# A change to a kernel

A Trainium2 kernel in raw Bass. Each change is traced through the code before it is run; then its result is given, and at the end why.

## The inputs

From the reference program:

~~~python
D_MODEL = 1024
BATCH = 1
SEQ = 256
DEPTH = 1
DEC_BATCH = 1
DEC_SEQ = 64
PAST_LEN = 512
CHUNK = 64
N_META = 16
H_R = 8
HEAD_R = 64
D_R = H_R * HEAD_R
LORA_W = 64
LORA_A = 64
LORA_G = 128
RWKV_IN = 3 * D_R + LORA_W + LORA_A + LORA_G
RWKV_SPLITS = (D_R, 2 * D_R, 3 * D_R, 3 * D_R + LORA_W, 3 * D_R + LORA_W + LORA_A)
LNX_EPS = 64e-5
H_F = 8
HEAD_F = 64
D_F = H_F * HEAD_F
FOX_IN = 3 * D_F + H_F
Q_BLOCK = 128
D_IN = RWKV_IN + FOX_IN
D_MIX = D_R + D_F
N_KEYS = 128
N_EXPERTS = N_KEYS * N_KEYS
PEER_HEADS = 8
PEER_TOPK = 16
D_KEY = 256
D_KEY_HALF = D_KEY // 2
PEER_BLOCK = 256
ALPHA = (2.0 * DEPTH) ** 0.25
BETA = (8.0 * DEPTH) ** -0.25
LN_EPS = 1e-5
kernel_name = 'rwkv7_fox_peer_streaming_step'
~~~

The reference program's inputs, by name, type and shape:

~~~text
x_prompt: float32 [1, 256, 1024]
x_sample: float32 [1, 64, 1024]
state_rwkv_shift: float32 [1, 1, 1, 1792]
state_rwkv_wkv: float32 [1, 1, 8, 64, 64]
cache_fox_k: float32 [1, 1, 512, 8, 64]
cache_fox_v: float32 [1, 1, 512, 8, 64]
cache_fox_logf: float32 [1, 1, 512, 8]
meta_tokens: float32 [16, 1024]
ln_in_g: float32 [1024]
ln_in_b: float32 [1024]
w_in: float32 [1, 1024, 3336]
rwkv_mix: float32 [1, 1792]
rwkv_w0: float32 [1, 512]
rwkv_w2: float32 [1, 64, 512]
rwkv_a0: float32 [1, 512]
rwkv_a2: float32 [1, 64, 512]
rwkv_g2: float32 [1, 128, 512]
rwkv_k_k: float32 [1, 512]
rwkv_k_a: float32 [1, 512]
rwkv_r_k: float32 [1, 8, 64]
rwkv_lnx_g: float32 [1, 512]
rwkv_lnx_b: float32 [1, 512]
fox_b_f: float32 [1, 8]
fox_norm_g: float32 [1, 512]
w_out: float32 [1, 1024, 1024]
ln1_g: float32 [1, 1024]
ln1_b: float32 [1, 1024]
peer_w_q: float32 [1, 1024, 2048]
peer_keys1: float32 [1, 128, 128]
peer_keys2: float32 [1, 128, 128]
peer_u: float32 [1, 16384, 1024]
peer_v: float32 [1, 16384, 1024]
ln2_g: float32 [1, 1024]
ln2_b: float32 [1, 1024]
~~~

## The kernel

This version passes the check below. Parts that the changes do not touch are left out, as marked.

~~~python
from contextlib import ExitStack
import numpy as np
import concourse.bass as bass
from concourse import mybir
ALU = mybir.AluOpType
ACT = mybir.ActivationFunctionType
AX_X = mybir.AxisListType.X
F32 = mybir.dt.float32
F32R = mybir.dt.float32r
U32 = mybir.dt.uint32
P = 128
D = 1024
KT = D // P
N_META, SEQ, DEC, PAST = 16, 256, 64, 512
TP = N_META + SEQ
T = TP + DEC
H, HD = 8, 64
NJ = H * HD // P
RW_TILES = 14
CH = 64
PADP = -(-TP // CH) * CH
TC = PADP + DEC
NG = TC // P
QB = 104
# ... lines 25 to 31 stand in the diff
XQ = 4
PH = 8
ALPHA = 2.0 ** 0.25
LN_EPS = 1e-5
LNX_EPS = 64e-5
# ... lines 37 to 40 left out
GIT = 12
NGR = T // 4
OH_SLOTS, GRID_BANKS = 4, 6
# ... lines 44 to 55 left out
I_K = V_ITEMS
I_Q = I_K + K_ITEMS
# ... lines 58 to 64 left out
UNITS = (PROMPT_UNITS[:12] + [("s", 0, 0), ("s", 1, 0)] + PROMPT_UNITS[12:18] + [("s", 2, 0), ("s", 3, 0)]
# ... lines 66 to 68 left out
def taken(f):
    act = FILL[f][0] in "GVF"
    return act, sum((x[0] in "GVF") == act for x in FILL[:f + 1])
# ... lines 72 to 86 left out
def unit_shape(u):
# ... lines 88 to 90 left out
    rows = min(QB, TP - QB * b)
    tiles = [(QB * i, min(QB, TP - QB * i)) for i in range(b + 1)]
    return rows, sum(n for _, n in tiles), tiles
def build(nc, xT, cols, wbig, wf, w2a2, g2, keysT, ckT, cv, clf, s0T, uT, vE,
          yT, wkvo, ko, vpo, vso, lfo, sho):
    ctx = ExitStack()
    with ctx:
# ... lines 98 to 105 left out
            def put(self, name, shape, dt=F32):
                n = int(np.prod(shape[1:])) * 4
                n = -(-n // 32) * 32
                t = at(name, shape, self.pos, dt)
                self.pos += n
                assert self.pos <= self.end, (name, self.pos - self.end)
                return t
# ... lines 113 to 153 left out
        pos = routing.put("pos", [P, 16], U32)
# ... lines 155 to 169 left out
        ones2 = last.put("ones2", [P, P])
        XF = last.put("XF", [P, KT, T])
        SQF = last.put("SQF", [P, KT, T])
        SDF = last.put("SDF", [P, T])
        m = Region(BASE, TAIL)
# ... lines 175 to 182 stand in the diff
        ones8_at = m.pos
        ones8 = m.put("ones8", [H, KEYS])
        w2s_at = m.pos
        w2s = m.put("w2s", [P, NJ * P])
        g2s = m.put("g2s", [P, NJ * P])
        wfl = at("wfl", [P, KT * H], m.pos, F32R)
# ... lines 189 to 197 left out
        DL = m.put("DL", [P, NJ, TC // CH])
        att_at = m.pos
# ... lines 200 to 206 left out
        pr = m.put("pr", [P, 2, KEYS])
        pt = m.put("pt", [P, 2, 5 * P])
        st = m.put("st", [P, 2, 4])
        att_end = m.pos
# ... lines 211 to 222 stand in the diff
        kN = g.put("kN", [P, H, HD])
# ... lines 224 to 229 stand in the diff
        o = Region(att_at + 2 * PH * T * 4, att_end)
        X1 = o.put("X1", [P, KT, T])
        SQ1 = o.put("SQ1", [P, KT, T])
        assert o.pos <= g.pos - 2 * KT * T * 4
        wring_at = m.pos
# ... lines 235 to 238 left out
        Zs = at("Zs", [P, 2, NJ, HD], m.pos)
        pb = m.put("pb", [P, 3, TC + 1])
        BH = [m.put("BH0", [P, TC]), m.put("BH1", [P, TC]), at("BH2", [P, TC], w2s_at), at("BH3", [P, TC], ones8_at)]
# ... lines 242 to 248 left out
        AR = r2.put("AR", [P, 2, NJ, TC])
        LS = r2.put("LS", [P, NJ, TC])
        PS = ctx.enter_context(nc.psum_tensor("PS", [P, 8, 512], F32))
# ... lines 252 to 267 left out
        s_fill, s_fill_act, s_fill_dve = (sem(x) for x in ("s_fill", "s_fill_act", "s_fill_dve"))
        s_nat, s_natev, s_A, s_Aev, s_tt, s_tn, s_tnev, s_nm, s_lx, s_xs, s_ly, s_up = (
            sem(x) for x in ("s_nat", "s_natev", "s_A", "s_Aev", "s_tt", "s_tn", "s_tnev", "s_nm", "s_lx", "s_xs",
                             "s_ly", "s_up"))
        s_akv, s_akvev, s_w1, s_w1ev, s_y1, s_y1ev, s_z, s_zev, s_ya, s_yaev, s_ms, s_stt, s_y, s_yev = (
            sem(x) for x in ("s_akv", "s_akvev", "s_w1", "s_w1ev", "s_y1", "s_y1ev", "s_z", "s_zev", "s_ya", "s_yaev",
                             "s_ms", "s_stt", "s_y", "s_yev"))
# ... lines 275 to 289 left out
        def col(name, k=0, n=1, rows=P):
            c = COLS[name] + k
            return colv[0:rows, c:c + n]
        def over(ap2, n):
            return ap2.unsqueeze(1).to_broadcast([ap2.shape[0], n, ap2.shape[1]])
# ... lines 295 to 298 left out
        def head(h):
            return h // 2, HD * (h % 2)
        def scaled(k, n, c):
            return c if isinstance(k, int) else k * n + c
# ... lines 303 to 308 stand in the diff
            sp.dma_start(colv[:], cols).then_inc(s_cols, 16)
            for q in range(XQ):
                ks = slice(KT // XQ * q, KT // XQ * (q + 1))
                sp.dma_start(xin[:, ks, :], xT[:, ks, :]).then_inc(s_x[q], 16)
# ... lines 313 to 344 left out
            for i in range(I_WO, N_ITEMS):
                load(i)
                if i == I_WO + RAWS - 1:
                    sp.wait_ge(s_stt, 6)
# ... lines 349 to 370 left out
        def _(pool):
            n = [0]
            def own(ins):
                n[0] += 1
                ins.then_inc(s_pool, 1)
                pool.wait_ge(s_pool, n[0])
            def select(t, pattern, op, base, cm, fill):
                own(nc.gpsimd.affine_select(out=t, in_=t, pattern=pattern, compare_op=op, fill=fill, base=base,
                                            channel_multiplier=cm))
            nc.gpsimd.memset(ones[:], 1.0 / D).then_inc(s_onesg, 1)
            own(nc.gpsimd.memset(ident[:], 0.0))
            select(ident[:], [[-1, P]], ALU.not_equal, 0, 1, 1.0)
            own(nc.gpsimd.memset(blk[:], 0.0))
# ... lines 384 to 401 stand in the diff
            own(nc.gpsimd.memset(amask[:], 0.0))
            select(amask[:], [[-1, P]], ALU.is_ge, 0, 1, NEG)
            own(nc.gpsimd.memset(keep[:], 1.0))
            own(nc.gpsimd.memset(keep[:, 0:TC:CH], 0.0))
            own(nc.gpsimd.memset(ones8[:], 1.0))
            own(nc.gpsimd.memset(qx[HD:KX, :, :], 0.0))
            select(qx[HD:KX, :, :], [[-1, H], [0, T]], ALU.not_equal, 0, 1, 1.0)
# ... lines 409 to 414 left out
            for dst, src in ((kx[HD:KX, :, 0:TP], lf[:, 3, 0:TP]), (kx[HD:KX, :, TP:T], lfs[:, 1, PAST:KEYS]),
                             (ckx[HD:KX, :, :], lfs[:, 1, 0:PAST])):
                nc.gpsimd.tensor_scalar(dst, over(src, H), -1.0, 0.0, ALU.mult, ALU.add).then_inc(s_negc, 1)
# ... lines 418 to 432 left out
            for gi in range(NG):
                for l in range(1, 6):
                    for hf in range(2):
                        if l == 1:
# ... lines 437 to 443 stand in the diff
            wlo_of(I_WO + 1)
            def lo(c, q):
                pool.wait_ge(s_hhi2, c + 1)
                cols_ = slice(256 * (q % 2), 256 * (q % 2) + 256)
# ... lines 448 to 453 left out
            select(identb[:], [[-1, P]], ALU.not_equal, 0, 1, 1.0)
            own(nc.gpsimd.iota(iotak[:], pattern=[[1, NK]], base=0, channel_multiplier=0,
                               allow_small_or_imprecise_dtypes=True))
            own(nc.gpsimd.iota(iota16[:], pattern=[[0, 16], [1, 16]], base=0, channel_multiplier=0,
# ... lines 458 to 465 left out
            k = slice(0, KT // 2)
            nc.gpsimd.tensor_tensor(H1s[:, k, :], H1h[:, k, :].bitcast(F32), H1l[:, k, :].bitcast(F32),
                                    ALU.add).then_inc(s_h1s, 1)
            def grids(k, q):
                g_ = q if by_dve(q) else q - 3
                if by_dve(q):
                    pool.wait_ge(s_oh, scaled(k, GIT, q + 1))
                    tok = bass.ds(scaled(k, 4 * GIT, 4 * q), 4)
                    nc.gpsimd.tensor_tensor(oh[q % OH_SLOTS][:, 1, :, :], oh[q % OH_SLOTS][:, 1, :, :], along(pairg[:, tok], NK),
                                            ALU.mult).then_inc(s_ohb_pool, 1)
                elif g_ >= 0 or not isinstance(k, int):
                    weigh(scaled(k, per(g_), before(g_) + 1), before(g_) % 2, scaled(k, 4 * GIT, 4 * g_))
            def weigh(n, slot, t0):
                pool.wait_ge(s_gev, n)
                w = W[:, :, bass.ds(t0, 4)].rearrange("p e t -> p t e")
                nc.gpsimd.tensor_tensor(w, gridv[:, slot, :].rearrange("p (t e) -> p t e", e=NI), w,
                                        ALU.mult).then_inc(s_w_pool, 1)
# ... lines 483 to 494 left out
        def _(act):
            n = [0]
            def own(ins):
                n[0] += 1
                ins.then_inc(s_act, 1)
                act.wait_ge(s_act, n[0])
            def A(out, in_, f, **kw):
                return nc.scalar.activation(out, in_, f, **kw)
# ... lines 503 to 509 left out
            def whi_of(i):
# ... lines 511 to 513 left out
                A(whi[i % HIS][:], raw[i % RAWS][:], ACT.Copy).then_inc(s_whi, 1)
            def evacuate(i):
                if i < V_ITEMS:
                    if i == V_ITEMS - 1:
                        act.wait_ge(s_item, V_ITEMS)
                        for b in range(NQB):
                            A(vp[0:QB, b, :], PS[0:QB, 4 + b, :], ACT.Copy).then_inc(s_vev, 1)
                        A(vs[HD:P, 4, :], PS[HD:P, 3 + NQB, :], ACT.Copy).then_inc(s_vev, 1)
# ... lines 522 to 524 left out
                if i < I_RW:
                    dst, j, scale = (kx, i - I_K, 1.0) if i < I_Q else (qx, i - I_Q, HD ** -0.5)
                    A(dst[0:HD, 2 * j, :], b[0:HD, 0:T], ACT.Copy, scale=scale)
                    A(dst[0:HD, 2 * j + 1, :], b[HD:P, 0:T], ACT.Copy, scale=scale).then_inc(s_pev, 1)
# ... lines 529 to 536 left out
                A(s[:, PADP + 1:TC + 1], b[:, TP:T], ACT.Copy).then_inc(s_pev, 1)
            def attention(s):
                if s < NU:
                    rows, keys, _ = unit_shape(UNITS[s])
# ... lines 541 to 544 left out
                    A(pr[0:rows, s % 2, 0:keys], flat(PS, 512 * b, keys)[0:rows], ACT.Exp,
                      bias=st[0:rows, s % 2, 1:2], accum_out=st[0:rows, s % 2, 2:3]).then_inc(s_exp, 1)
                if 1 <= s <= NU:
                    u = s - 1
                    rows, _, tiles = unit_shape(UNITS[u])
# ... lines 550 to 562 left out
                if s >= 2:
# ... lines 564 to 566 left out
                    if kind == "s":
                        A(oT[:, a, TP:T], PS[:, 6 + u % 2, 0:DEC], ACT.Copy).then_inc(s_oev, 1)
                    else:
                        rows = unit_shape(UNITS[u])[0]
                        j, o_ = head(a)
                        A(oT[o_:o_ + HD, j, QB * qb:QB * qb + rows], PS[o_:o_ + HD, 6 + u % 2, 0:rows],
                          ACT.Copy).then_inc(s_oev, 1)
# ... lines 574 to 577 left out
            A(wfh[:], wfs[:], ACT.Copy).then_inc(s_wfh, 1)
            for j in range(KT):
                act.wait_ge(s_ln, j + 1)
                A(hTh[:, j, :], hT[:, j, :], ACT.Copy).then_inc(s_hhi, 1)
# ... lines 582 to 588 left out
            def channels(r):
# ... lines 590 to 592 left out
                if r == 2:
                    act.wait_ge(s_xm, 2)
                    A(xm[:, 13, :], xm[:, 13, :], ACT.Sigmoid).then_inc(s_tanh, 1)
                    for j in range(NJ):
                        act.wait_ge(s_lora, 2 * j + 1)
                        A(AR[:, 0, j, :], PS[:, 6, 0:TC], ACT.Sigmoid, bias=col("w0", j)).then_inc(s_loev, 1)
                        act.wait_ge(s_lora, 2 * j + 2)
                        A(AA[:, j, :], PS[:, 7, 0:TC], ACT.Sigmoid, bias=col("a0", j)).then_inc(s_loev, 1)
                if 3 <= r < 3 + NJ:
# ... lines 602 to 605 left out
                    A(BH[j][:], xm[:, NJ + j, :], ACT.Square, scale=col("k_k", j)).then_inc(s_kksq, 1)
                if r == 4:
                    act.wait_ge(s_ls, 1)
                    A(AR[:, 1, :, :], LS[:], ACT.Exp, scale=CDEC).then_inc(s_d, 1)
                if r == 5:
                    act.wait_ge(s_lprev, 1)
                    A(AR[:, 0, :, :], AR[:, 0, :, :], ACT.Exp, scale=CDEC).then_inc(s_dprev, 1)
                if r == 6:
                    A(LS[:], LS[:], ACT.Exp, scale=-CDEC).then_inc(s_dprev, 1)
                if r == 8:
                    act.wait_ge(s_rn, NJ)
                    for j in range(NJ):
                        A(BH[j][:], BH[j][:], ACT.Sqrt).then_inc(s_kkrt, 1)
# ... lines 619 to 629 left out
            def fill(f):
                kind, x = kind_of(f - 1)
                if kind == "M":
                    act.wait_ge(s_fill_dve, taken(f - 1)[1])
                    A(GSQ[:], AR[:, 0, :, P * x:P * x + P], ACT.Square).then_inc(s_gsq, 1)
                if kind == "F":
                    act.wait_ge(s_fn, x + 1)
                    A(MXh[:, x, :], oT[:, x, :], ACT.Copy).then_inc(s_mxh, 1)
                kind, x = kind_of(f - 2)
                if kind == "V":
                    act.wait_ge(s_gy, x + 1)
                    A(MXh[:, NJ:KT, P * x:P * x + P], AR[:, 0, :, P * x:P * x + P], ACT.Copy).then_inc(s_mxh, 1)
# ... lines 642 to 645 left out
                if kind == "G":
                    A(xm[:, NJ + x, :], b[:, 0:TC], ACT.Copy).then_inc(s_fill_act, 1)
                if kind == "V":
                    A(GSD[:].rearrange("p j t -> p (j t)"), b, ACT.Sqrt, bias=LNX_EPS).then_inc(s_fill_act, 1)
                if kind == "F":
                    A(FSQ[:, x, :], b[:, 0:T], ACT.Sqrt, bias=1e-6).then_inc(s_fill_act, 1)
            act.wait_ge(s_oev, NU)
            act.wait_ge(s_out, 16 * (NQB + 4))
            for gi in range(NG):
                for k, dst in enumerate((vN, bN, kN, AX)):
                    act.wait_ge(s_nat, 4 * gi + k + 1)
                    if k == 0 and gi:
                        act.wait_ge(s_ya, gi)
                    src = PS[:, 6 + k % 2, :].rearrange("p (h c) -> p h c", c=HD)
# ... lines 660 to 667 stand in the diff
                if gi == 0:
                    A(FSQ[:], oT[:], ACT.Square).then_inc(s_osq, 1)
                for l in range(1, 6):
                    for hf in range(2):
# ... lines 672 to 686 stand in the diff
            act.wait_ge(s_gc, 1)
            A(GSQ[:], AR[:, 0, :, P * (NG - 1):TC], ACT.Square).then_inc(s_gsq, 1)
            act.wait_ge(s_fill, len(FILL) + 2)
            A(GSD[:].rearrange("p j t -> p (j t)"), PS[:, 7, :], ACT.Sqrt, bias=LNX_EPS).then_inc(s_fill_act, 1)
            act.wait_ge(s_gy, NG)
            for a, z, w in chunk_tokens(NG - 1):
                ins = A(MXh[:, NJ:KT, z:z + w], AR[:, 0, :, a:a + w], ACT.Copy)
# ... lines 694 to 699 left out
            for j in range(KT):
                act.wait_ge(s_ln, KT + j + 1)
                A(H1h[:, j, :], X1[:, j, :], ACT.Copy).then_inc(s_h1h, 1)
            def quarter(c, q, load):
# ... lines 704 to 707 left out
                A(hhiq[q % 4][:], hraw[q // 2 % 4][:, 256 * (q % 2):256 * (q % 2) + 256], ACT.Copy).then_inc(s_hhi2, 1)
            for i in range(I_WQ, N_ITEMS):
                if i > I_WQ:
# ... lines 711 to 713 left out
                    A(QT[:, q, :], PS[:, (i - 1) % 2, 0:T], ACT.Copy).then_inc(s_qev, 1)
            act.wait_ge(s_item, N_ITEMS)
            A(QT[:, 2 * PH - 1, :], PS[:, (N_ITEMS - 1) % 2, 0:T], ACT.Copy).then_inc(s_qev, 1)
            for c in range(4):
                quarter(c, c, 16)
            for k in range(12):
                act.wait_ge(s_scp, k + 1)
                A(scores[:, 512 * k:512 * k + 512], PS[:, 2 + k % 2, :], ACT.Copy).then_inc(s_scev, 1)
# ... lines 722 to 747 left out
            def gates(k, q):
                act.wait_ge(s_oh, scaled(k, GIT, q + 1))
                for x in range(4):
                    o_ = oh[q % OH_SLOTS][:, 1, x, :]
# ... lines 752 to 754 left out
            def fetch(k, g_):
# ... lines 756 to 758 left out
                A(gridv[:, before(g_) % 2, :], PS[:, 2 + g_ % GRID_BANKS, :], ACT.Copy).then_inc(s_gev, 1)
# ... lines 760 to 772 left out
            def down(e, s, load):
                if not isinstance(e, int) or e >= 2:
                    act.wait_ge(s_down, e * 2 - 2)
                A(Wh[s][:], W[:, bass.ds(e, 1), :].rearrange("p a t -> p (a t)"), ACT.Copy).then_inc(s_wh, 1)
                for b in range(2):
# ... lines 778 to 780 left out
                    A(hhv[2 * s + b][:], hraw[2 * s + b][:], ACT.Copy).then_inc(s_vhi, 1)
# ... lines 782 to 793 left out
        def _(pe):
            mm = nc.tensor.matmul
# ... lines 796 to 839 left out
            def scores_of(s):
                kind, a, qb = UNITS[s]
                rows, keys, tiles = unit_shape(UNITS[s])
# ... lines 843 to 852 left out
                for e in range(2):
                    h, o_ = 2 * a + e, HD * e
# ... lines 855 to 858 left out
            def transposes_of(u):
                kind = UNITS[u][0]
                rows, _, tiles = unit_shape(UNITS[u])
# ... lines 862 to 871 left out
            def values_of(u):
                kind, a, qb = UNITS[u]
                rows, _, tiles = unit_shape(UNITS[u])
# ... lines 875 to 881 left out
                for e in range(2 if kind == "s" else 1):
                    h = 2 * a + e if kind == "s" else a
                    o_ = head(h)[1]
# ... lines 885 to 924 left out
            def within(r):
                if 4 <= r < 4 + NJ:
# ... lines 927 to 929 left out
                    mm(PS[:, 7, 0:TC], blk[:], BH[j][:], start=True, stop=True).then_inc(s_n2, 1)
# ... lines 931 to 950 left out
            def fill(f):
                if f >= 2:
                    by_act, n = taken(f - 2)
                    pe.wait_ge(s_fill_act if by_act else s_fill_dve, n)
                kind, x = kind_of(f)
                b = PS[:, 6 + f % 2, :]
                if kind == "G":
                    pe.wait_ge(s_tanh, 2)
                    ins = mm(b[:, 0:TC], g2s[:, P * x:P * x + P], xm[:, 13, :], start=True, stop=True)
                if kind == "B":
                    ins = mm(b, blk[:], xm[:, 0:NJ, :].rearrange("p j t -> p (j t)")[:, 512 * x:512 * x + 512], start=True,
                             stop=True)
                if kind == "M":
                    pe.wait_ge(s_yev, 2 * x + 2)
                    ins = mm(b.rearrange("p (j t) -> p j t", j=NJ), blk[:], AR[:, 0, :, P * x:P * x + P], start=True, stop=True)
                if kind == "V":
                    pe.wait_ge(s_gsq, x + 1)
                    ins = mm(b, blk[:], GSQ[:].rearrange("p j t -> p (j t)"), start=True, stop=True)
                if kind == "F":
                    pe.wait_ge(s_osq, 1)
                    ins = mm(b[:, 0:T], blk[:], FSQ[:, x, :], start=True, stop=True)
                ins.then_inc(s_fill, 1)
            pe.wait_ge(s_oev, NU)
            for gi in range(NG):
                tok = slice(P * gi, P * gi + P)
# ... lines 976 to 1017 stand in the diff
                    for hf in range(2):
                        n = 10 * gi + 2 * (l - 1) + hf
                        pe.wait_ge(s_nm, n + 1)
                        if l == 1:
# ... lines 1022 to 1075 stand in the diff
                    cc = 2 * gi + c
                    s_in = cc if cc < 5 else 6
                    if c:
                        pe.wait_ge(s_stt, cc)
                    for h in range(H):
                        j, o_ = head(h)
                        ins = mm(PS[o_:o_ + HD, c, HD * j:HD * j + HD], MT[o_:o_ + HD, c, j, :], states[o_:o_ + HD, s_in, j, :],
                                 start=True, stop=True)
                    ins.then_inc(s_ms, 1)
                    for h in range(H):
                        j, o_ = head(h)
                        ins = mm(PS[o_:o_ + HD, 2 + c, CH * j:CH * j + CH], states[o_:o_ + HD, s_in, j, :],
                                 Y1[o_:o_ + HD, j, CH * c:CH * c + CH], start=True, stop=True)
                    ins.then_inc(s_y, 1)
            FOX, RWKV = range(0, NJ), range(NJ, KT)
            pe.wait_ge(s_stt, 2 * NG)
            pe.wait_ge(s_yev, 2 * NG)
            mm(PS[:, 6, :].rearrange("p (j t) -> p j t", j=NJ), blk[:], AR[:, 0, :, P * (NG - 1):TC], start=True,
# ... lines 1094 to 1097 left out
            mm(PS[:, 7, :], blk[:], GSQ[:].rearrange("p j t -> p (j t)"), start=True, stop=True).then_inc(s_fill, 1)
# ... lines 1099 to 1107 left out
            mm(PS[:, MEAN_BANK, 0:T], ones[:], SD[:], start=True, stop=True).then_inc(s_mean, 1)
# ... lines 1109 to 1114 left out
            for tt, t0 in enumerate((0, P, T - P)):
                for k4 in range(4):
# ... lines 1117 to 1119 left out
                    for x in range(4):
                        q = 4 * k4 + x
                        ins = mm(PS[:, 2 + k % 2, P * x:P * x + P], QT[:, q, t0:t0 + P], kst[:, q % 2, :], start=True, stop=True)
# ... lines 1123 to 1189 left out
        def _(dve):
            v = nc.vector
            n = [0]
            def own(ins):
                n[0] += 1
                ins.then_inc(s_dve, 1)
                dve.wait_ge(s_dve, n[0])
            def tt(out, a, b, op):
                return v.tensor_tensor(out, a, b, op)
# ... lines 1199 to 1202 left out
            def norm_apply(n, X, out, sd, g_, b_, lo=None):
# ... lines 1204 to 1206 left out
                for j in range(KT + 3 if lo else KT + 1):
# ... lines 1208 to 1213 left out
                    if lo and j >= 3:
                        dst, hi, hi_done, done = lo
# ... lines 1216 to 1234 left out
            def maxima(u):
                rows, keys, _ = unit_shape(UNITS[u])
# ... lines 1237 to 1239 left out
            def probabilities(u):
                rows, keys, _ = unit_shape(UNITS[u])
# ... lines 1242 to 1246 left out
            def channels(h):
# ... lines 1248 to 1296 left out
                if h == 24:
                    tt(LS[:], k_, LS[:], ALU.mult).then_inc(s_prep, 1)
            for i in range(I_WO):
                if 2 <= i < I_RW:
                    wlo_of(i + 1)
                if i == V_ITEMS - 1:
# ... lines 1303 to 1307 left out
                    v.tensor_tensor_scan(lfs[:, 1, :], ones8[:], lfs[:, 0, :], 0.0, ALU.mult, ALU.add).then_inc(s_logf, 1)
# ... lines 1309 to 1343 left out
            def trailing(x):
                for a, z, w in chunk_tokens(x):
                    ins = tt(MXl[:, NJ:KT, z:z + w], AR[:, 0, :, a:a + w], MXh[:, NJ:KT, z:z + w].bitcast(F32), ALU.subtract)
                ins.then_inc(s_mxl, 1)
            def fill(f):
# ... lines 1349 to 1352 left out
                if kind == "B":
                    c = slice(512 * x, 512 * x + 512)
                    v.scalar_tensor_tensor(AA[:].rearrange("p j t -> p (j t)")[:, c], b, float(HD),
                                           v_.rearrange("p j t -> p (j t)")[:, c], ALU.mult, ALU.mult).then_inc(s_fill_dve, 1)
                if kind == "M":
                    y = AR[:, 0, :, P * x:P * x + P]
                    tt(y, y, b.rearrange("p (j t) -> p j t", j=NJ), ALU.subtract).then_inc(s_fill_dve, 1)
                if kind == "V":
                    dve.wait_ge(s_fill_act, taken(f)[1])
                    own(head_norm(x, False))
                if kind == "F":
                    dve.wait_ge(s_fill_act, taken(f)[1])
                    own(v.reciprocal(FSQ[:, x, :], FSQ[:, x, :]))
                    own(tt(oT[:, x, :], oT[:, x, :], FSQ[:, x, :], ALU.mult))
                    v.tensor_scalar(oT[:, x, :], oT[:, x, :], col("fnorm", x), None, ALU.mult).then_inc(s_fn, 1)
                kind, x = kind_of(f - 1)
                if kind == "V":
                    dve.wait_ge(s_fill_dve, taken(FILL.index("B2"))[1])
# ... lines 1371 to 1374 left out
                    tt(MXl[:, x, :], oT[:, x, :], MXh[:, x, :].bitcast(F32), ALU.subtract).then_inc(s_mxl, 1)
                kind, x = kind_of(f - 2)
                if kind == "V":
                    dve.wait_ge(s_gy, x + 1)
# ... lines 1379 to 1423 stand in the diff
                dve.wait_ge(s_yaev, gi + 1)
                for c in range(2):
                    cc = 2 * gi + c
                    s_to = cc + 1 if cc < 5 else 7
                    dve.wait_ge(s_ms, cc + 1)
                    own(tt(states[:, s_to, :, :], PS[:, c, 0:NJ * HD].rearrange("p (j v) -> p j v", j=NJ),
                           along(DL[:, :, cc], HD), ALU.mult))
                    tt(states[:, s_to, :, :], states[:, s_to, :, :], Zs[:, c, :, :], ALU.add).then_inc(s_stt, 1)
                    dve.wait_ge(s_y, cc + 1)
                    y = AR[:, 0, :, CH * cc:CH * cc + CH]
                    tt(y, y, PS[:, 2 + c, 0:NJ * CH].rearrange("p (j t) -> p j t", j=NJ), ALU.add).then_inc(s_yev, 1)
            dve.wait_ge(s_yev, 2 * NG)
            fill(len(FILL))
            dve.wait_ge(s_fill, len(FILL) + 1)
            y = AR[:, 0, :, P * (NG - 1):TC]
            tt(y, y, PS[:, 6, :].rearrange("p (j t) -> p j t", j=NJ), ALU.subtract).then_inc(s_gc, 1)
            dve.wait_ge(s_gc, 1)
            dve.wait_ge(s_fill_act, taken(len(FILL) - 1)[1] + 1)
# ... lines 1442 to 1446 left out
            for i in range(I_WO, I_WQ):
# ... lines 1448 to 1450 left out
                v.scalar_tensor_tensor(X1[:, i - I_WO, :], hT[:, i - I_WO, :], ALPHA, PS[:, i % 2, 0:T], ALU.mult,
                                       ALU.add).then_inc(s_wo, 1)
                k = i - I_WO
                if k:
# ... lines 1455 to 1457 left out
                    tt(SD[:], X1[:, 0, :] if k == 1 else SD[:], X1[:, k, :], ALU.add).then_inc(s_sum, 1)
# ... lines 1459 to 1515 left out
            tt(best[:], best[:], along(gsum[:], 16), ALU.mult).then_inc(s_routed, 1)
            for x, dst in enumerate((pair1, pair2, pairg)):
                dve.wait_ge(s_pt, x + 1)
                v.tensor_copy(dst[:, 0:2 * P], PS[:, 4 + x, 0:2 * P]).then_inc(s_pairs, 1)
                v.tensor_copy(dst[:, 2 * P:T], PS[:, 4 + x, 2 * P + 3 * P - T:3 * P]).then_inc(s_pairs, 1)
            def one_hots(k, q):
                if q >= OH_SLOTS or not isinstance(k, int):
                    dve.wait_ge(s_grid, scaled(k, GIT, q - (OH_SLOTS - 1)))
                tok = bass.ds(scaled(k, 4 * GIT, 4 * q), 4)
                tt(oh[q % OH_SLOTS][:], iotak[:].unsqueeze(1).unsqueeze(1).to_broadcast([P, 2, 4, NK]),
                   pair12[:, :, tok].unsqueeze(3).to_broadcast([P, 2, 4, NK]), ALU.is_equal).then_inc(s_oh, 1)
            def weigh(k, g_):
                dve.wait_ge(s_grid, scaled(k, GIT, g_ + 1))
                w = W[:, :, bass.ds(scaled(k, 4 * GIT, 4 * g_), 4)].rearrange("p e t -> p t e")
                tt(w, PS[:, 2 + g_ % GRID_BANKS, :].rearrange("p (t e) -> p t e", e=NI), w, ALU.mult).then_inc(s_w_dve, 1)
# ... lines 1531 to 1592 left out
    ins = {
        "xT": x.reshape(T, KT, P).transpose(2, 1, 0),
        "cols": cols,
        "wbig": np.stack(items),
        "wf": w_in[:, RW + 3 * DR:].reshape(KT, P, H).transpose(1, 0, 2).reshape(P, KT * H),
        "w2a2": np.concatenate([a["rwkv_w2"][0], a["rwkv_a2"][0]]),
# ... lines 1599 to 1630 left out
~~~

## The check

Each version is built for the chip and then run in the instruction-level simulator with its race detector on. The run must end, and the outputs must be finite and agree with the reference within bounds. A version can fail by a data race, a semaphore race, a deadlock, NaN or inf, wrong values, a read of memory that it has not written, or a refusal by the build. The simulator fills memory that was never written with NaN and refuses most reads of bytes that still belong to an earlier tile.

## Change 1, to the kernel above

~~~diff
--- before.py
+++ after.py
@@ -25,7 +25,6 @@
 NQB = -(-TP // QB)
 KEYS = PAST + DEC
 MEAN_BANK, VAR_BANK = 2, 3
-A_BANKS = ((0, 2), (4, 0))
 NORM_ORDER = [list(range(KT)), list(range(KT)), [2, 3, 0, 1, 4, 5, 6, 7]]
 KX = HD + H
 NK = 128
@@ -175,8 +174,8 @@
         ident = m.put("ident", [P, P])
         ones = m.put("ones", [P, P])
         blk = m.put("blk", [P, P])
-        causal = m.put("causal", [P, 2 * P])
-        lev = m.put("lev", [P, 6, P])
+        causal = m.put("causal", [P, 2 * CH])
+        lev = m.put("lev", [P, 6, CH])
         eye2 = m.put("eye2", [P, HD])
         amask = m.put("amask", [P, P])
         keep = m.put("keep", [P, TC])
@@ -211,12 +210,12 @@
         xin = at("xin", [P, KT, T], att_at + 24576)
         SQ0 = at("SQ0", [P, KT, T], att_at + 24576 + KT * T * 4)
         g = Region(att_at, att_end)
-        NR = g.put("NR", [P, H, 2 * P])
-        AK = g.put("AK", [P, H, 2 * P])
-        Tn = g.put("Tn", [P, H, P])
-        TT = g.put("TT", [P, H, P])
-        Xs = g.put("Xs", [P, H, P])
-        Nm = g.put("Nm", [P, 2, H // 2, P])
+        NR = g.put("NR", [P, 2, NJ, 2, CH])
+        AK = g.put("AK", [P, 2, NJ, 2, CH])
+        Tn = g.put("Tn", [P, 2, NJ, CH])
+        TT = g.put("TT", [P, 2, NJ, CH])
+        Xs = g.put("Xs", [P, 2, NJ, CH])
+        Nm = g.put("Nm", [P, 2, NJ, CH])
         AX = g.put("AX", [P, H, P])
         X12 = g.put("X12", [P, H, P])
         bN = g.put("bN", [P, H, HD])
@@ -224,6 +223,7 @@
         vN = g.put("vN", [P, H, HD])
         Y1 = g.put("Y1", [P, NJ, P])
         MT = g.put("MT", [P, 2, NJ, HD])
+        g.pos = att_at + 51200
         MXh = g.put("MXh", [P, KT, T], F32R)
         MXl = g.put("MXl", [P, KT, T], F32R)
         QT = at("QT", [P, 2 * PH, T], att_at)
@@ -303,6 +303,7 @@
         def weighed(eng):
             eng.wait_ge(s_w_pool, NGR // 3 * 2)
             eng.wait_ge(s_w_dve, NGR // 3)
+        CHUNKS = (slice(0, CH), slice(CH, P))
         block = ctx.enter_context(nc.Block())
         @block.sync
         def _(sp):
@@ -384,18 +385,18 @@
             for e in range(2):
                 own(nc.gpsimd.memset(blk[HD * e:HD * e + HD, HD * e:HD * e + HD], 1.0 / HD))
             own(nc.gpsimd.memset(causal[:], 1.0))
-            for e, base in ((0, -1), (1, 0)):
-                c = causal[:, P * e:P * e + P]
-                select(c, [[1, P]], ALU.is_ge, base, -1, 0.0)
-                own(nc.gpsimd.memset(c[0:CH, CH:P], 0.0))
             own(nc.gpsimd.memset(lev[:], 0.0))
-            for l in range(6):
-                b = 1 << l
-                v = lev[:, l, :].rearrange("p (g x b) -> p g x b", x=2, b=b)[:, :, 1, :]
-                own(nc.gpsimd.memset(v, 1.0))
-                pat = [[2 * b, P // (2 * b)], [0, b]]
-                select(v, [[-2 * b, P // (2 * b)], [0, b]], ALU.is_ge, 0, 1, 0.0)
-                select(v, pat, ALU.is_ge, b - 1, -1, 0.0)
+            for c in range(2):
+                rows = slice(CH * c, CH * c + CH)
+                for e, base in ((0, -1), (1, 0)):
+                    select(causal[rows, CH * e:CH * e + CH], [[1, CH]], ALU.is_ge, base, -1, 0.0)
+                for l in range(6):
+                    b = 1 << l
+                    v = lev[rows, l, :].rearrange("p (g x b) -> p g x b", x=2, b=b)[:, :, 1, :]
+                    own(nc.gpsimd.memset(v, 1.0))
+                    pat = [[2 * b, CH // (2 * b)], [0, b]]
+                    select(v, [[-2 * b, CH // (2 * b)], [0, b]], ALU.is_ge, 0, 1, 0.0)
+                    select(v, pat, ALU.is_ge, b - 1, -1, 0.0)
             own(nc.gpsimd.memset(eye2[:], 0.0))
             select(eye2[:], [[-1, HD]], ALU.not_equal, 0, 1, 1.0)
             select(eye2[:], [[-1, HD]], ALU.not_equal, -HD, 1, 1.0)
@@ -437,7 +438,7 @@
                             pool.wait_ge(s_Aev, 4 * gi + 2 * hf + 1)
                         if n_nm >= 2:
                             pool.wait_ge(s_lx, n_nm - 1)
-                        nc.gpsimd.tensor_tensor(Nm[:, hf, :, :], NR[:, 4 * hf:4 * hf + 4, 0:P], over(lev[:, l, :], 4),
+                        nc.gpsimd.tensor_tensor(Nm[:, hf, :, :], NR[:, hf, :, 0, :], over(lev[:, l, :], NJ),
                                                 ALU.mult).then_inc(s_nm, 1)
                         n_nm += 1
             wlo_of(I_WO)
@@ -660,8 +661,7 @@
                     A(dst[:, :, 0:HD], src, ACT.Copy).then_inc(s_natev, 1)
                 for hf in range(2):
                     act.wait_ge(s_tn, 2 * gi + hf + 1)
-                    A(Tn[:, 4 * hf:4 * hf + 4, :], PS[:, 4 + hf, :].rearrange("p (h c) -> p h c", c=P),
-                      ACT.Copy).then_inc(s_tnev, 1)
+                    A(Tn[:, hf].rearrange("p j c -> p (j c)"), PS[:, 4 + hf, 0:NJ * CH], ACT.Copy).then_inc(s_tnev, 1)
                     if hf == 0:
                         act.wait_ge(s_akv, gi + 1)
                         A(AX[:, :, HD:P], PS[:, 6, :].rearrange("p (h c) -> p h c", c=HD), ACT.Copy).then_inc(s_akvev, 1)
@@ -672,15 +672,15 @@
                         act.wait_ge(s_lx, 10 * gi + 2 * (l - 1) + hf + 1)
                         if l > 1 or gi:
                             act.wait_ge(s_ly, 10 * gi + 2 * (l - 1) + hf - 1)
-                        A(Xs[:, 4 * hf:4 * hf + 4, :], PS[:, hf, :].rearrange("p (h c) -> p h c", c=P),
-                          ACT.Copy).then_inc(s_xs, 1)
+                        A(Xs[:, hf].rearrange("p j c -> p (j c)"), PS[:, hf, 0:NJ * CH], ACT.Copy).then_inc(s_xs, 1)
                     fill(5 * gi + l - 1)
                 for hf in range(2):
                     act.wait_ge(s_w1, 2 * gi + hf + 1)
-                    A(X12[:, 4 * hf:4 * hf + 4, :], PS[:, hf, :].rearrange("p (h c) -> p h c", c=P),
+                    A(X12[:, hf::2, :], PS[:, hf, :].rearrange("p (h c) -> p h c", c=P),
                       ACT.Copy).then_inc(s_w1ev, 1)
                 act.wait_ge(s_ya, gi + 1)
-                A(AR[:, 0, :, P * gi:P * gi + P], PS[:, 7, :].rearrange("p (j t) -> p j t", j=NJ), ACT.Copy).then_inc(s_yaev, 1)
+                A(AR[:, 0, :, P * gi:P * gi + P].rearrange("p j (c t) -> p j c t", c=2),
+                  PS[:, 4:6, NJ * CH:2 * NJ * CH].rearrange("p c (j t) -> p j c t", t=CH), ACT.Copy).then_inc(s_yaev, 1)
             fill(len(FILL))
             whi_of(I_WO)
             whi_of(I_WO + 1)
@@ -976,42 +976,39 @@
                 for k, src in enumerate(("v", "b", "k", "a")):
                     if k == 0:
                         pe.wait_ge(s_prep, 1)
-                        if gi:
-                            pe.wait_ge(s_zev, gi)
+                    if k < 2 and gi:
+                        by_act, n = taken(5 * gi - 2 + k if (5 * gi - 2) % 2 == k else 5 * gi - 1 - k)
+                        pe.wait_ge(s_fill_act if by_act else s_fill_dve, n)
                     if k >= 2:
                         pe.wait_ge(s_natev, 4 * gi + k - 1)
-                    if k == 1 and gi:
-                        pe.wait_ge(s_yaev, gi)
                     for j in range(NJ):
                         t = {"v": xm[:, 8 + j, tok], "b": BH[j][:, tok], "k": LS[:, j, tok], "a": AR[:, 0, j, tok]}[src]
                         ins = nc.tensor.transpose(PS[:, 6 + k % 2, P * j:P * j + P], t, ident[:])
                     ins.then_inc(s_nat, 1)
-                for hf in range(2):
-                    if gi and not hf:
-                        pe.wait_ge(s_stt, 2 * gi)
-                        pe.wait_ge(s_yev, 2 * gi)
-                    for x in range(2):
-                        if hf and x:
-                            pe.wait_ge(s_Aev, 4 * gi + 1)
-                        for hh in range(4):
-                            h = 4 * hf + hh
-                            j, o_ = head(h)
-                            src = LS[o_:o_ + HD, j, tok] if x else BH[j][o_:o_ + HD, tok]
-                            out = PS[:, A_BANKS[hf][x] + hh % 2, 256 * (hh // 2):256 * (hh // 2) + 256]
-                            ins = mm(out.rearrange("p (x t) -> p x t", x=2), src, AR[o_:o_ + HD, :, j, tok],
-                                     start=True, stop=True)
-                        ins.then_inc(s_A, 1)
+                if gi:
+                    pe.wait_ge(s_stt, 2 * gi)
+                    pe.wait_ge(s_yev, 2 * gi)
+                for x in range(2):
+                    for h in range(H):
+                        j, o_ = head(h)
+                        for c in range(2):
+                            t = slice(P * gi + CH * c, P * gi + CH * c + CH)
+                            src = LS[o_:o_ + HD, j, t] if x else BH[j][o_:o_ + HD, t]
+                            out = PS[CH * c:CH * c + CH, 2 * (h % 2) + x, 2 * CH * j:2 * CH * j + 2 * CH]
+                            ins = mm(out.rearrange("p (x t) -> p x t", x=2), src, AR[o_:o_ + HD, :, j, t], start=True, stop=True)
+                    ins.then_inc(s_A, 1)
                 def transpose_start(hf):
                     pe.wait_ge(s_tt, 2 * gi + hf + 1)
-                    for hh in range(4):
-                        ins = nc.tensor.transpose(PS[:, 4 + hf, P * hh:P * hh + P], TT[:, 4 * hf + hh, :], ident[:])
+                    for j in range(NJ):
+                        for r in CHUNKS:
+                            ins = mm(PS[r, 4 + hf, CH * j:CH * j + CH], TT[r, hf, j, :], eye2[r, :], start=True, stop=True)
                     ins.then_inc(s_tn, 1)
-                pe.wait_ge(s_Aev, 4 * gi + 3)
                 transpose_start(0)
                 pe.wait_ge(s_Aev, 4 * gi + 4)
                 pe.wait_ge(s_natev, 4 * gi + 4)
                 for h in range(H):
-                    ins = mm(PS[:, 6, HD * h:HD * h + HD], AK[:, h, 0:P], vN[:, h, :], start=True, stop=True)
+                    for r in CHUNKS:
+                        ins = mm(PS[r, 6, HD * h:HD * h + HD], AK[r, h % 2, h // 2, 0, :], vN[r, h, :], start=True, stop=True)
                 ins.then_inc(s_akv, 1)
                 transpose_start(1)
                 for l in range(1, 6):
@@ -1022,54 +1019,54 @@
                             pe.wait_ge(s_tnev, 2 * gi + hf + 1)
                         else:
                             pe.wait_ge(s_up, n - 1)
-                        for hh in range(4):
-                            ins = mm(PS[:, hf, P * hh:P * hh + P], Nm[:, hf, hh, :], Tn[:, 4 * hf + hh, :], start=True, stop=True)
+                        for j in range(NJ):
+                            for r in CHUNKS:
+                                ins = mm(PS[r, hf, CH * j:CH * j + CH], Nm[r, hf, j, :], Tn[r, hf, j, :], start=True, stop=True)
                         ins.then_inc(s_lx, 1)
                     for hf in range(2):
                         n = 10 * gi + 2 * (l - 1) + hf
                         pe.wait_ge(s_xs, n + 1)
-                        for hh in range(4):
-                            h = 4 * hf + hh
+                        for j in range(NJ):
                             if l < 5:
-                                mm(PS[:, 2 + hf, P * hh:P * hh + P], TT[:, h, :], Xs[:, h, :], start=True, stop=True)
-                            ins = mm(PS[:, 4 + hf, P * hh:P * hh + P], Xs[:, h, :], TT[:, h, :], start=True, stop=True)
+                                for r in CHUNKS:
+                                    mm(PS[r, 2 + hf, CH * j:CH * j + CH], TT[r, hf, j, :], Xs[r, hf, j, :], start=True, stop=True)
+                            for r in CHUNKS:
+                                ins = mm(PS[r, 4 + hf, CH * j:CH * j + CH], Xs[r, hf, j, :], TT[r, hf, j, :], start=True, stop=True)
                         ins.then_inc(s_ly, 1)
                     if l == 1:
                         pe.wait_ge(s_akvev, gi + 1)
                     fill(5 * gi + l - 1)
                 for hf in range(2):
                     pe.wait_ge(s_up, 10 * gi + 9 + hf)
-                    for hh in range(4):
-                        h = 4 * hf + hh
-                        ins = mm(PS[:, hf, P * hh:P * hh + P], TT[:, h, :], AX[:, h, :], start=True, stop=True)
+                    for j in range(NJ):
+                        for r in CHUNKS:
+                            ins = mm(PS[r, hf, P * j:P * j + P], TT[r, hf, j, :], AX[r, 2 * j + hf, :], start=True, stop=True)
                     ins.then_inc(s_w1, 1)
                 pe.wait_ge(s_w1ev, 2 * gi + 2)
                 for h in range(H):
                     j, o_ = head(h)
-                    ins = mm(PS[o_:o_ + HD, 2, P * j:P * j + P], X12[:, h, 0:HD], NR[:, h, P:2 * P], start=True, stop=True)
+                    for c, r in enumerate(CHUNKS):
+                        ins = mm(PS[o_:o_ + HD, 2 + c, CH * j:CH * j + CH], X12[r, h, 0:HD], NR[r, h % 2, j, 1, :], start=True, stop=True)
                 ins.then_inc(s_y1, 1)
-                for c in range(2):
-                    r = slice(CH * c, CH * c + CH)
-                    for h in range(H):
-                        j, o_ = head(h)
-                        ins = mm(PS[o_:o_ + HD, 3 + c, HD * j:HD * j + HD], X12[r, h, 0:HD], bN[r, h, :], start=True, stop=True)
+                for h in range(H):
+                    j, o_ = head(h)
+                    for c, r in enumerate(CHUNKS):
+                        out = PS[o_:o_ + HD, 2 + c, NJ * CH + HD * j:NJ * CH + HD * j + HD]
+                        ins = mm(out, X12[r, h, 0:HD], bN[r, h, :], start=True, stop=True)
                 ins.then_inc(s_y1, 1)
-                for f in (5 * gi + 3, 5 * gi + 4):
-                    by_act, n = taken(f)
-                    pe.wait_ge(s_fill_act if by_act else s_fill_dve, n)
-                for c in range(2):
-                    r = slice(CH * c, CH * c + CH)
-                    for h in range(H):
-                        j, o_ = head(h)
-                        out = PS[o_:o_ + HD, 5 + c, HD * j:HD * j + HD]
+                for h in range(H):
+                    j, o_ = head(h)
+                    for c, r in enumerate(CHUNKS):
+                        out = PS[o_:o_ + HD, 4 + c, HD * j:HD * j + HD]
                         mm(out, bN[r, h, :], X12[r, h, HD:P], start=True, stop=False)
                         ins = mm(out, kN[r, h, :], vN[r, h, :], start=False, stop=True)
                 ins.then_inc(s_z, 1)
                 for h in range(H):
                     j, o_ = head(h)
-                    out = PS[o_:o_ + HD, 7, P * j:P * j + P]
-                    mm(out, X12[:, h, HD:P], NR[:, h, P:2 * P], start=True, stop=False)
-                    ins = mm(out, vN[:, h, :], AK[:, h, P:2 * P], start=False, stop=True)
+                    for c, r in enumerate(CHUNKS):
+                        out = PS[o_:o_ + HD, 4 + c, NJ * CH + CH * j:NJ * CH + CH * j + CH]
+                        mm(out, X12[r, h, HD:P], NR[r, h % 2, j, 1, :], start=True, stop=False)
+                        ins = mm(out, vN[r, h, :], AK[r, h % 2, j, 1, :], start=False, stop=True)
                 ins.then_inc(s_ya, 1)
                 pe.wait_ge(s_y1ev, 2 * gi + 2)
                 for c in range(2):
@@ -1379,45 +1376,42 @@
                     dve.wait_ge(s_mxh, hi_count(f - 2))
                     trailing(x)
             for gi in range(NG):
+                def masked(hf, x, dst):
+                    dve.wait_ge(s_A, 2 * gi + x + 1)
+                    tt(dst[:, hf].rearrange("p j x t -> p j (x t)"), PS[:, 2 * hf + x, :].rearrange("p (j c) -> p j c", j=NJ),
+                       over(causal[:], NJ), ALU.mult).then_inc(s_Aev, 1)
+                if gi:
+                    dve.wait_ge(s_ya, gi)
                 for hf in range(2):
-                    for x, dst in enumerate((NR, AK)):
-                        dve.wait_ge(s_A, 4 * gi + 2 * hf + x + 1)
-                        if gi and hf == 0 and x == 0:
-                            dve.wait_ge(s_ya, gi)
-                        for b in range(2):
-                            h0 = 4 * hf + b
-                            ins = tt(dst[:, h0:h0 + 3:2, :], PS[:, A_BANKS[hf][x] + b, :].rearrange("p (h c) -> p h c", c=2 * P),
-                                     over(causal[:], 2), ALU.mult)
-                        ins.then_inc(s_Aev, 1)
+                    masked(hf, 0, NR)
                     dve.wait_ge(s_Aev, 4 * gi + 2 * hf + 1)
-                    hs = slice(4 * hf, 4 * hf + 4)
-                    own(tt(TT[:, hs, :], NR[:, hs, 0:P], over(lev[:, 0, :], 4), ALU.mult))
-                    tt(TT[:, hs, :], TT[:, hs, :], over(ident[:], 4), ALU.add).then_inc(s_tt, 1)
+                    own(tt(TT[:, hf], NR[:, hf, :, 0, :], over(lev[:, 0, :], NJ), ALU.mult))
+                    tt(TT[:, hf], TT[:, hf], over(eye2[:], NJ), ALU.add).then_inc(s_tt, 1)
+                    masked(hf, 1, AK)
                 for l in range(1, 6):
                     for hf in range(2):
-                        hs = slice(4 * hf, 4 * hf + 4)
                         dve.wait_ge(s_ly, 10 * gi + 2 * (l - 1) + hf + 1)
                         if l == 1:
                             dve.wait_ge(s_tt, 2 * gi + hf + 1)
                             dve.wait_ge(s_tnev, 2 * gi + hf + 1)
                         if l < 5:
-                            tt(Tn[:, hs, :], Tn[:, hs, :], PS[:, 2 + hf, :].rearrange("p (h c) -> p h c", c=P), ALU.add)
-                        tt(TT[:, hs, :], TT[:, hs, :], PS[:, 4 + hf, :].rearrange("p (h c) -> p h c", c=P),
+                            tt(Tn[:, hf], Tn[:, hf], PS[:, 2 + hf, 0:NJ * CH].rearrange("p (j c) -> p j c", c=CH), ALU.add)
+                        tt(TT[:, hf], TT[:, hf], PS[:, 4 + hf, 0:NJ * CH].rearrange("p (j c) -> p j c", c=CH),
                            ALU.add).then_inc(s_up, 1)
                     if l < 5:
                         dve.wait_ge(s_up, 10 * gi + 2 * l)
                     fill(5 * gi + l - 1)
                 dve.wait_ge(s_y1, 2 * gi + 1)
-                tt(Y1[:], PS[:, 2, :].rearrange("p (j t) -> p j t", j=NJ), AR[:, 1, :, P * gi:P * gi + P],
-                   ALU.add).then_inc(s_y1ev, 1)
+                tt(Y1[:].rearrange("p j (c t) -> p j c t", c=2), PS[:, 2:4, 0:NJ * CH].rearrange("p c (j t) -> p j c t", t=CH),
+                   AR[:, 1, :, P * gi:P * gi + P].rearrange("p j (c t) -> p j c t", c=2), ALU.add).then_inc(s_y1ev, 1)
                 dve.wait_ge(s_y1, 2 * gi + 2)
                 for c in range(2):
-                    ins = tt(MT[:, c, :, :], PS[:, 3 + c, 0:NJ * HD].rearrange("p (j k) -> p j k", k=HD), over(eye2[:], NJ),
-                             ALU.add)
+                    ins = tt(MT[:, c, :, :], PS[:, 2 + c, NJ * CH:NJ * CH + NJ * HD].rearrange("p (j k) -> p j k", k=HD),
+                             over(eye2[:], NJ), ALU.add)
                 ins.then_inc(s_y1ev, 1)
                 dve.wait_ge(s_z, gi + 1)
                 for c in range(2):
-                    ins = tt(Zs[:, c, :, :], PS[:, 5 + c, 0:NJ * HD].rearrange("p (j v) -> p j v", j=NJ),
+                    ins = tt(Zs[:, c, :, :], PS[:, 4 + c, 0:NJ * HD].rearrange("p (j v) -> p j v", j=NJ),
                              along(DL[:, :, 2 * gi + c], HD), ALU.mult)
                 ins.then_inc(s_zev, 1)
                 dve.wait_ge(s_zev, gi + 1)
~~~

### Trace

1. The hunks, in order.
- `A_BANKS` goes; the A products now use banks `2*(h%2)+x`, 0 to 3.
- `causal` becomes [128,128], `lev` [128,6,64]; later addresses, `att_at` included, move down 2048 bytes.
- `NR`, `AK`, `Tn`, `TT`, `Xs`, `Nm` halve, indexed by head parity `hf` and `j`; `g.pos` is pinned to `att_at + 51200`.
- `CHUNKS` is partitions 0-63 and 64-127.
- GpSimd builds the masks per half; `Nm` reads `NR[:, hf, :, 0, :]`.
- ScalarE: `Tn` from banks 4+hf, `Xs` from bank hf, `X12[:, hf::2]`, `AR[:,0]` from banks 4-5, columns 256-511.
- TensorE: new waits on the fill semaphores; `s_zev`, `s_yaev` waits removed; `s_A` twice per group; the changed matmuls are split by chunk; y1 and MT in banks 2-3, z and ya in banks 4-5.
- VectorE: `masked`, reordered `s_Aev`, new banks for `Y1`, `MT`, `Zs`.

2. Sizes. TP = 272, PADP = 320, TC = 384, NG = 3. The old region before `MXh` was 8192·2 + 4096·6 + 2048·5 = 51200 bytes, equal to the pinned value, so the `o.pos` assertion keeps its offsets relative to `att_at`. The new tiles total 34816 and fit below it.

3. Semaphore counts. `s_A` reaches 2gi+1 after x=0 and 2gi+2 after x=1; `masked` waits `2 * gi + x + 1`. `s_Aev` per group: NR0 gives 4gi+1, AK0 4gi+2, NR1 4gi+3, AK1 4gi+4. The waits for `4 * gi + 2 * hf + 1` on VectorE and GpSimd name NR[hf], as needed. TensorE waits 4gi+4 before reading `AK`. Does `masked(0, 0)` read bank 0 while TensorE writes? The x=1 matmuls go to banks 1 and 3; `masked(0,1)` waits for all of them. No overlap there.

4. Fill waits before the transposes. The index is `5gi-2+k if (5gi-2)%2 == k else 5gi-1-k`. For gi=1: k=0, 3%2=1, so index 4, bank 6+4%2 = 6; k=1 gives 3+1 = 4, again bank 6. Transpose k=1 writes bank 7, whose last user is fill 3. For gi=2: k=0, 8%2=0, index 8, bank 6; k=1, index 9-1 = 8, bank 6 again, while fill 9 holds bank 7.

5. Is bank 7 then unguarded? At gi=1, fill 3 precedes fill 4, but the order only carries if both are consumed by the same engine; `FILL` is left out. At gi=2 the wait names fill 8 while fill 9 is the later one. Transitive cover exists for both consumers: TensorE waited `s_y1ev >= 2gi+2` in the previous group, and VectorE issues that after its `fill(5gi+4)`; it also waited `s_w1ev`, which ScalarE increments after its own `fill`. Those are later instructions on strict-FIFO queues, so the reads of fill 9 precede them. Whether the detector credits same-engine order cannot be fixed from the printed lines; this stays a possible race at gi ≥ 1 only.

6. Row tiles. The Trainium skill, "PSUM — Partial Sum Buffer", states that different column tiles may share a bank on disjoint partitions, while different row tiles may not access one bank at once, a collision measured within one bank × quadrant. Each split is tested.
- A products: row = `o_`, bank = `2*(h%2)+x`; one row tile per bank.
- `transpose_start`, akv, lx, ly, w1: operands at `r`, output at `PS[r, ...]`; the two row tiles share a bank but write disjoint quadrants (0-1 against 2-3).
- y1, MT, z, ya: row tile `r` = c, bank 2+c or 4+c; one row tile per bank.
Each accumulation pair (`start=True`, then `start=False`) is adjacent, so no other first matmul clears its bits between.

7. Banks 2-3 after the level loop. TensorE issues the y1 matmuls into `PS[o_:.., 2 + c, 0:256]`, increments `s_y1` to 2gi+1, and with no wait issues the MT matmuls into `PS[o_:.., 2 + c, 256:512]`. VectorE does `dve.wait_ge(s_y1, 2 * gi + 1)` and then reads `PS[:, 2:4, 0:NJ * CH]` on all 128 partitions. Is that read ordered against the MT writes? With gi=0: the wait is met at `s_y1` = 1, while sixteen MT matmuls write banks 2 and 3, partitions 0-127. Nothing holds either side; `s_y1ev` is only awaited by TensorE after `s_ya`. The columns are disjoint, but the same page says a TensorE write and a VectorE read on one bank × quadrant collide even at disjoint columns. Before the change `Y1` read bank 2 while MT went to banks 3 and 4. This is a PSUM bank conflict in the first group.

8. Banks 4-5. The z matmuls write columns 0-255 and increment `s_z`; the ya matmuls follow into columns 256-511 of the same banks. VectorE waits `s_z >= gi + 1` and reads `PS[:, 4 + c, 0:256]` for `Zs` while ya is still writing. ScalarE then waits `s_ya` only and reads `PS[:, 4:6, 256:512]`, unordered with the VectorE read of the same banks. Formerly these were banks 5-6 and 7. Two more conflicts of the same kind follow.

9. Removed waits. `s_zev` and `s_yaev` guarded banks 6-7; the next write to bank 4 is `transpose_start(0)`, behind `s_stt >= 2gi`, which VectorE raises after `dve.wait_ge(s_yaev, gi + 1)` and `s_zev`. That reuse is closed. The dropped `s_Aev >= 4gi+3` guarded bank 4 as an A bank, which it no longer is.

10. Values and coverage. `masked` reads all 512 columns of banks 0-3, written for j 0-3 at 128 columns each on both halves. `Tn` and `Xs` copy only columns 0-255, the written ones. `eye2[r, :]` is an identity on each half through the two selects with base 0 and -64, so the matmul transposes `TT[r]`. The masks on rows 64-127 are right only if the select counts channels from the slice start; the Trainium skill does not say, so wrong values stay possible.

11. Weighing. Step 7 follows from printed lines on every schedule, at gi=0, with step 8 directly behind it; both rank above the possible fill race of step 5 and above any value mismatch, which shows only at the end. The row-tile sharing of step 6 would be of the same class if flagged. The remaining doubt is whether the detector tracks PSUM by bank or only by bytes. The forecast is a data race: the `Y1` read of banks 2-3 against the MT matmuls.

Verdict before the run: it fails with a data race (chance of passing: 24 in 100).

### Result

The version failed with a data race.

~~~text
PsumBankConflict: PSUM bank conflict (core 0): DVE READ(PS) and the earlier PE WRITE(PS) both use PSUM bank 2, partitions 0-31, and nothing orders them: the earlier instruction is PE instruction #1234 and engine DVE is only synchronized with PE instructions through #1221.
Prior Instruction I-4259 :  PE Matmult out=[dt.float32@PS_set+1472:[[4096, 64], [1, 64]]] in=[dt.float32@bN_154_set+384:[[512, 64], [1, 64]], dt.float32@X12_153_set+768:[[1024, 64], [1, 64]]] start_tensor_calc=True stop_tensor_calc=True tile_size=(64, 64) tile_position=(0, 0) 
Current Instruction I-7501 : DVE TensorTensor wait:S[s_y1]>=1 out=[dt.float32@Y1_157_set:[[512, 128], [1, 512]]] in=[dt.float32@PS_set+1024:[[4096, 128], [64, 4], [512, 2], [1, 64]], dt.float32@AR_184_set+1536:[[3072, 128], [384, 4], [1, 128]]] op=AluOpType.add  update:S[s_y1ev]++1
~~~

## Trying a fix

Step 7: DVE's `Y1` read, released by `s_y1`>=1, meets PE #1234, an `X12`/`bN` MT matmul in bank 2; `PsumBankConflict` says DVE knows PE only through #1221. Step 8 found banks 4-5 alike. Readers must await both writers, and ScalarE must await VectorE's `Zs` read.

~~~diff
--- before.py
+++ after.py
@@ -680,4 +680,5 @@
                       ACT.Copy).then_inc(s_w1ev, 1)
                 act.wait_ge(s_ya, gi + 1)
+                act.wait_ge(s_zev, gi + 1)
                 A(AR[:, 0, :, P * gi:P * gi + P].rearrange("p j (c t) -> p j c t", c=2),
                   PS[:, 4:6, NJ * CH:2 * NJ * CH].rearrange("p c (j t) -> p j c t", t=CH), ACT.Copy).then_inc(s_yaev, 1)
@@ -1402,5 +1403,5 @@
                         dve.wait_ge(s_up, 10 * gi + 2 * l)
                     fill(5 * gi + l - 1)
-                dve.wait_ge(s_y1, 2 * gi + 1)
+                dve.wait_ge(s_y1, 2 * gi + 2)
                 tt(Y1[:].rearrange("p j (c t) -> p j c t", c=2), PS[:, 2:4, 0:NJ * CH].rearrange("p c (j t) -> p j c t", t=CH),
                    AR[:, 1, :, P * gi:P * gi + P].rearrange("p j (c t) -> p j c t", c=2), ALU.add).then_inc(s_y1ev, 1)
@@ -1410,5 +1411,5 @@
                              over(eye2[:], NJ), ALU.add)
                 ins.then_inc(s_y1ev, 1)
-                dve.wait_ge(s_z, gi + 1)
+                dve.wait_ge(s_ya, gi + 1)
                 for c in range(2):
                     ins = tt(Zs[:, c, :, :], PS[:, 4 + c, 0:NJ * HD].rearrange("p (j v) -> p j v", j=NJ),
~~~

VectorE now reads banks 2-3 after the MT writes and banks 4-5 after the ya writes; ScalarE follows its `Zs` read. TensorE raises `s_ya` before awaiting `s_y1ev`, so no cycle forms. The `k == 1` fill wait names the wrong fill, but earlier `s_w1ev` and `s_y1ev` waits cover both readers. Hidden faults in left-out lines, chiefly the 2048-byte address shift, remain the main risk; a pass is likely. Chance of passing: 84 in 100.

The patched version passed the check.

The patched version passed, which bears out that the added waits order banks 2-5; it was not run on a chip. No run tested the two waits for banks 4-5 alone. The patch cures the fault and keeps the packed layout. It gives up the overlap of the `Y1` read with the MT matmuls and of the `Zs` read with ya and ScalarE's copy. With VectorE's `s_y1` wait left at `2 * gi + 1`, a TensorE wait for `s_y1ev` at `2 * gi + 1` before the MT matmuls could close banks 2-3 instead; the two waits together would deadlock. That version was not run.

## Why change 1 failed

The deciding rule is in the Trainium skill, "PSUM — Partial Sum Buffer": a TensorE write and a VectorE read on one bank × quadrant collide even at disjoint columns; a ScalarE read with a VectorE read does too.

Before the change the MT products went to banks `3 + c`, apart from the bank that `Y1` read.

By that page a chip would be harmed when the accesses overlap, with status 1004 and wrong reads (not run).

The trace in hindsight. The forecast was right, and step 7 decided it. The message settles the doubt of step 11: between two engines the detector tracks PSUM by bank and quadrant, not only by bytes. The conflicts of step 8 were not reported, since the run stopped earlier. The race that step 5 left possible is closed by the `s_w1ev` and `s_y1ev` waits and queue order, although the `k == 1` wait names the wrong fill; this takes each engine's `fill(f)` to read the bank of fill f, and the lines that set `b` there are left out. The patched version keeps the fill waits (step 5), the row-tile split (step 6) and the masks (step 10), so those doubts are settled for the simulator only; the chip is not run.

To carry over. When a change packs two matmul results into column halves of one PSUM bank, check that every TensorE write to that bank and quadrant is ordered either before or after each evacuation, and that no other engine's access to it is left unordered with that evacuation; disjoint columns give no protection.
